# A third home for the fourth input tile, half in the expert-row ring and half in the arena, with staged ring hand-over and a faster projection pace

A Trainium2 kernel in raw Bass, reviewed for correctness before it was run.

## The reference

~~~python
import math
import jax, jax.numpy as jnp
from jax import lax
import numpy as np
D_MODEL = 1024
BATCH = 1
SEQ = 1024
DEPTH = 1
DEC_BATCH = 8
DEC_SEQ = 16
PAST_LEN = 256
CHUNK = 64
QBLOCK = 128
HEAD_DIM = 64
DIFF_HEADS = 8
DIFF_COMP = HEAD_DIM // 2
SB_HEADS = 8
DIFF_WIDTH = DIFF_HEADS * HEAD_DIM
SB_WIDTH = SB_HEADS * HEAD_DIM
MIX_WIDTH = DIFF_WIDTH + SB_WIDTH
IN_COLS = 3 * MIX_WIDTH
ROPE_THETA = 10000.0
NORM_EPS = 1e-6
SUBLN_EPS = 1e-5
PEER_HEADS = 8
PEER_KEYS = 128
N_EXPERTS = PEER_KEYS * PEER_KEYS
PEER_TOPK = 16
PEER_QDIM = 256
PEER_HALF = PEER_QDIM // 2
PEER_BLOCK = 128
PLE_DIM = 256
kernel_name = 'stream_diff_stickbreak_peer'
def _rmsnorm(x, g, eps=NORM_EPS):
    x32 = x.astype(jnp.float32)
    y = x32 * lax.rsqrt(jnp.mean(x32 * x32, axis=-1, keepdims=True) + eps)
    return (y * g.astype(jnp.float32)).astype(x.dtype)
def _rope(x, pos):
    d = x.shape[-1]
    inv = ROPE_THETA ** (-jnp.arange(0, d, 2, dtype=jnp.float32) / d)
    ang = pos.astype(jnp.float32)[:, None] * inv[None, :]
    cos = jnp.cos(ang)[None, :, None, :]
    sin = jnp.sin(ang)[None, :, None, :]
    x32 = x.astype(jnp.float32)
    x1, x2 = jnp.split(x32, 2, axis=-1)
    return jnp.concatenate([x1 * cos - x2 * sin, x1 * sin + x2 * cos], axis=-1).astype(x.dtype)
def _rope_diff(x, pos):
    b, s, h, _ = x.shape
    return _rope(x.reshape(b, s, h * 2, DIFF_COMP), pos).reshape(b, s, h, 2 * DIFF_COMP)
def _diff_attend(q, q_pos, k, v, k_pos, lam):
    b, nq, h, _ = q.shape
    nk = k.shape[1]
    qc = q.reshape(b, nq, h, 2, DIFF_COMP)
    kc = k.reshape(b, nk, h, 2, DIFF_COMP)
    s = jnp.einsum('bqhcd,bkhcd->bhcqk', qc, kc).astype(jnp.float32) * (DIFF_COMP ** -0.5)
    visible = (k_pos[None, :] // CHUNK) <= (q_pos[:, None] // CHUNK)
    s = jnp.where(visible, s, -jnp.inf)
    prob = jax.nn.softmax(s, axis=-1)
    w = prob[:, :, 0] - lam * prob[:, :, 1]
    return jnp.einsum('bhqk,bkhd->bqhd', w, v.astype(jnp.float32))
def _sb_attend(q, q_pos, k, v, k_pos):
    z = jnp.einsum('bqhd,bkhd->bhqk', q, k).astype(jnp.float32) * (HEAD_DIM ** -0.5)
    earlier = k_pos[None, :] < q_pos[:, None]
    log_keep = jnp.where(earlier, jax.nn.log_sigmoid(-z), 0.0)
    log_keep_after = lax.cumsum(log_keep, axis=3, reverse=True) - log_keep
    wts = jnp.where(earlier, jnp.exp(jax.nn.log_sigmoid(z) + log_keep_after), 0.0)
    return jnp.einsum('bhqk,bkhd->bqhd', wts, v.astype(jnp.float32))
def _sweep(fn, q, q_pos):
    b, nq = q.shape[:2]
    if nq <= QBLOCK:
        return fn(q, q_pos)
    nb = nq // QBLOCK
    qb = q.reshape((b, nb, QBLOCK) + q.shape[2:]).swapaxes(0, 1)
    pb = q_pos.reshape(nb, QBLOCK)
    ob = lax.map(lambda args: fn(args[0], args[1]), (qb, pb))
    return ob.swapaxes(0, 1).reshape((b, nq) + ob.shape[3:])
def _peer(c, w_query, sub_keys, expert_u, expert_v):
    t = c.shape[0]
    q = (c @ w_query).reshape(t, PEER_HEADS, 2, PEER_HALF)
    s = jnp.einsum('thpd,pnd->thpn', q, sub_keys).astype(jnp.float32)
    s1, i1 = lax.top_k(s[:, :, 0], PEER_TOPK)
    s2, i2 = lax.top_k(s[:, :, 1], PEER_TOPK)
    cand = (s1[..., :, None] + s2[..., None, :]).reshape(t, PEER_HEADS, PEER_TOPK * PEER_TOPK)
    cidx = (i1[..., :, None] * PEER_KEYS + i2[..., None, :]).reshape(t, PEER_HEADS, PEER_TOPK * PEER_TOPK)
    top, sel = lax.top_k(cand, PEER_TOPK)
    idx = jnp.take_along_axis(cidx, sel, axis=-1)
    g = jax.nn.softmax(top, axis=-1)
    u = expert_u[idx]
    act = jax.nn.gelu(jnp.einsum('td,thkd->thk', c, u).astype(jnp.float32), approximate=False)
    coef = (g * act).astype(c.dtype)
    return jnp.einsum('thk,thkd->td', coef, expert_v[idx])
def _channel(c, w_query, sub_keys, expert_u, expert_v):
    b, s, d = c.shape
    t = b * s
    flat = c.reshape(t, d)
    if t > PEER_BLOCK and t % PEER_BLOCK == 0:
        blocks = flat.reshape(t // PEER_BLOCK, PEER_BLOCK, d)
        out = lax.map(lambda blk: _peer(blk, w_query, sub_keys, expert_u, expert_v), blocks).reshape(t, d)
    else:
        out = _peer(flat, w_query, sub_keys, expert_u, expert_v)
    return out.reshape(b, s, d)
def _mixers(a, pos, w_in, w_out, g_subln, lam, lam_init, cache):
    b, s, _ = a.shape
    proj = (a @ w_in).reshape(b, s, 6, DIFF_HEADS, HEAD_DIM)
    qd = _rope_diff(proj[:, :, 0], pos)
    kd = _rope_diff(proj[:, :, 1], pos)
    vd = proj[:, :, 2]
    qs = proj[:, :, 3]
    ks = proj[:, :, 4]
    vs = proj[:, :, 5]
    if cache is None:
        kd_all, vd_all, ks_all, vs_all = kd, vd, ks, vs
        k_pos = pos
    else:
        ck_d, cv_d, ck_s, cv_s = cache
        past = ck_d.shape[1]
        kd_all = jnp.concatenate([ck_d.astype(kd.dtype), kd], axis=1)
        vd_all = jnp.concatenate([cv_d.astype(vd.dtype), vd], axis=1)
        ks_all = jnp.concatenate([ck_s.astype(ks.dtype), ks], axis=1)
        vs_all = jnp.concatenate([cv_s.astype(vs.dtype), vs], axis=1)
        k_pos = jnp.concatenate([jnp.arange(past, dtype=jnp.int32), pos])
    diff = _sweep(lambda qb, pb: _diff_attend(qb, pb, kd_all, vd_all, k_pos, lam), qd, pos)
    diff = _rmsnorm(diff, g_subln, SUBLN_EPS) * (1.0 - lam_init)
    sb = _sweep(lambda qb, pb: _sb_attend(qb, pb, ks_all, vs_all, k_pos), qs, pos)
    heads = jnp.concatenate([diff.reshape(b, s, DIFF_WIDTH), sb.reshape(b, s, SB_WIDTH)], axis=-1).astype(a.dtype)
    return heads @ w_out, (kd, vd, ks, vs)
def setup_inputs(seed: int = 0) -> dict:
    key = jax.random.key(seed)
    ks = jax.random.split(key, 26)
    f32 = jnp.float32
    def nrm(k, shape, scale=1.0):
        return jax.random.normal(k, shape, f32) * scale
    def gain(k, shape):
        return 1.0 + 0.05 * jax.random.normal(k, shape, f32)
    kv_d = (DEPTH, DEC_BATCH, PAST_LEN, DIFF_HEADS, HEAD_DIM)
    kv_s = (DEPTH, DEC_BATCH, PAST_LEN, SB_HEADS, HEAD_DIM)
    return {
        'x_prompt': nrm(ks[0], (BATCH, SEQ, D_MODEL)),
        'x_sample': nrm(ks[1], (DEC_BATCH, DEC_SEQ, D_MODEL)),
        'cache_diff_k': nrm(ks[2], kv_d),
        'cache_diff_v': nrm(ks[3], kv_d),
        'cache_sb_k': nrm(ks[4], kv_s),
        'cache_sb_v': nrm(ks[5], kv_s),
        'p_prompt': nrm(ks[6], (DEPTH, BATCH, SEQ, PLE_DIM)),
        'p_sample': nrm(ks[7], (DEPTH, DEC_BATCH, DEC_SEQ, PLE_DIM)),
        'g_mix': gain(ks[8], (DEPTH, D_MODEL)),
        'w_in': nrm(ks[9], (DEPTH, D_MODEL, IN_COLS), D_MODEL ** -0.5),
        'lambda_q1': nrm(ks[10], (DEPTH, DIFF_COMP), 0.1),
        'lambda_k1': nrm(ks[11], (DEPTH, DIFF_COMP), 0.1),
        'lambda_q2': nrm(ks[12], (DEPTH, DIFF_COMP), 0.1),
        'lambda_k2': nrm(ks[13], (DEPTH, DIFF_COMP), 0.1),
        'g_subln': gain(ks[14], (DEPTH, HEAD_DIM)),
        'w_out': nrm(ks[15], (DEPTH, MIX_WIDTH, D_MODEL), MIX_WIDTH ** -0.5),
        'g_ffn': gain(ks[16], (DEPTH, D_MODEL)),
        'w_query': nrm(ks[17], (DEPTH, D_MODEL, PEER_HEADS * PEER_QDIM), D_MODEL ** -0.5),
        'sub_keys': nrm(ks[18], (DEPTH, 2, PEER_KEYS, PEER_HALF), PEER_HALF ** -0.5),
        'expert_u': nrm(ks[19], (DEPTH, N_EXPERTS, D_MODEL), D_MODEL ** -0.5),
        'expert_v': nrm(ks[20], (DEPTH, N_EXPERTS, D_MODEL), PEER_HEADS ** -0.5),
        'g_ple': gain(ks[21], (DEPTH, D_MODEL)),
        'w_pgate': nrm(ks[22], (DEPTH, D_MODEL, D_MODEL), D_MODEL ** -0.5),
        'w_ple': nrm(ks[23], (DEPTH, PLE_DIM, D_MODEL), PLE_DIM ** -0.5),
        'g_final': gain(ks[24], (D_MODEL,)),
    }
def reference(x_prompt, x_sample, cache_diff_k, cache_diff_v, cache_sb_k, cache_sb_v, p_prompt, p_sample,
              g_mix, w_in, lambda_q1, lambda_k1, lambda_q2, lambda_k2, g_subln, w_out, g_ffn, w_query,
              sub_keys, expert_u, expert_v, g_ple, w_pgate, w_ple, g_final):
    def run(x, p, pos, caches):
        h = x
        rows = []
        for i in range(DEPTH):
            lam_init = 0.8 - 0.6 * math.exp(-0.3 * i)
            lam = (jnp.exp(jnp.sum(lambda_q1[i].astype(jnp.float32) * lambda_k1[i].astype(jnp.float32)))
                   - jnp.exp(jnp.sum(lambda_q2[i].astype(jnp.float32) * lambda_k2[i].astype(jnp.float32)))
                   + lam_init)
            cache_i = None if caches is None else tuple(c[i] for c in caches)
            a = _rmsnorm(h, g_mix[i])
            mixed, new_rows = _mixers(a, pos, w_in[i], w_out[i], g_subln[i], lam, lam_init, cache_i)
            h = h + mixed
            h = h + _channel(_rmsnorm(h, g_ffn[i]), w_query[i], sub_keys[i], expert_u[i], expert_v[i])
            gate = jax.nn.sigmoid((_rmsnorm(h, g_ple[i]) @ w_pgate[i]).astype(jnp.float32)).astype(h.dtype)
            h = h + (p[i] @ w_ple[i]) * gate
            rows.append(new_rows)
        y = _rmsnorm(h, g_final)
        stacked = tuple(jnp.stack([r[j] for r in rows]) for j in range(4))
        return y, stacked
    pos_prompt = jnp.arange(x_prompt.shape[1], dtype=jnp.int32)
    past = cache_diff_k.shape[2]
    pos_sample = past + jnp.arange(x_sample.shape[1], dtype=jnp.int32)
    y_prompt, (dk_p, dv_p, sk_p, sv_p) = run(x_prompt, p_prompt, pos_prompt, None)
    y_sample, (dk_s, dv_s, sk_s, sv_s) = run(x_sample, p_sample, pos_sample,
                                             (cache_diff_k, cache_diff_v, cache_sb_k, cache_sb_v))
    return (y_prompt, y_sample, dk_p, dv_p, sk_p, sv_p, dk_s, dv_s, sk_s, sv_s)
_drawn_inputs = setup_inputs
def setup_inputs(seed=0):
    import zlib
    import numpy as np
    out = dict(_drawn_inputs(seed))
    spreads = {}
    factors = {'lambda_q2': 200.0, 'g_ple': 7.068}
    for name, (base, spread) in spreads.items():
        noise = np.random.default_rng([zlib.crc32(name.encode()), seed]).standard_normal(out[name].shape)
        drawn = base * np.exp(spread * noise) if base else spread * noise
        out[name] = __import__('jax').numpy.asarray(drawn.astype(out[name].dtype))
    for name, factor in factors.items():
        out[name] = (out[name] * factor).astype(out[name].dtype)
    return out
~~~

## The kernel before

This version passed the check below.

Parts that the change does not touch are left out, as marked.

~~~python
from contextlib import ExitStack
import concourse.bass as bass
from concourse import mybir
F32 = mybir.dt.float32
U32 = mybir.dt.uint32
ALU = mybir.AluOpType
ACT = mybir.ActivationFunctionType
AX = mybir.AxisListType
P = 128
D = 1024
KC = D // P
W = 512
TP = 8
T = TP + 1
EPS = 1e-6
QD, KD, VD, QS, KS, VS = range(6)
TURNED = {QD: 0, KD: 1, QS: 2, KS: 3}
def stage_semaphores(nc, ctx):
    taken = []
    def clear():
        nc.clear_and_free_semaphores(taken)
        nc.all_engine_barrier()
    def sem(name):
        taken.append(nc.alloc_semaphore(name))
        return taken[-1]
    ctx.callback(clear)
    return sem
HEADS, TOP, SIDE = 8, 16, 128
ROWS = HEADS * TOP
STEPS = HEADS * T
U_RING, V_RING, DIAGS = 4, 8, 4
B, S, PAST = 8, 16, 256
KEYS = PAST + S
SAMPLE_ROWS = 80
SLOT = SAMPLE_ROWS // (B + 2)
EARLY = 3
USES = 12
GROUP_OF = {2: QD, 3: KD, 5: QS, 7: KS, 8: VD, 10: VS}
TURN_OF = {4: QD, 6: KD, 9: QS, 11: KS}
AHEAD = 2
FIRST_ATTENDED, FIRST_ROUTED = 12, 80
PACE = ((-ROWS, 27), (-64, 52), (-60, 53), (-51, 54), (-38, 54), (0, 58), (10, 75), (FIRST_ROUTED - 6, 2 * USES * T))
QUARTERS = 4
def vector_rows(step):
    e, s = divmod(step, HEADS)
    if 0 < step < 5:
        return tuple(range(15))
    if step < 8:
        return ((1, 3, 5, 7, 9, 11, 13), (5, 11), ())[step - 5] if step else ()
    if step == STEPS:
        return (1, 3, 5, 7, 9, 11, 13)
    if e == TP:
        return (1, 3, 5, 8, 11, 13) if s == 0 else (7, 8, 10, 11, 13, 14) if s == 1 else (1, 3, 5, 7, 9, 11, 13)
    if e == TP - 1 and 0 < s < 6:
        return (7, 9, 10, 11, 13, 14) if s == 1 else (1, 2, 4, 5, 7, 8, 10, 11, 13, 14)
    if e == TP - 1 and s >= 6:
        return (6, 13)
    if s == 0:
        return (2, 5, 8, 11, 14)
    if s == 1:
        return (7, 9, 11, 12, 14) if e > 4 else (7, 9, 11, 14)
    if s < 4:
        return (2, 5, 8, 11, 14) if e > 4 else (2, 6, 10, 14)
    return ((2, 6, 10, 14), (2, 6, 10, 13), (6, 13), ())[s - 4]
def attend_and_sum_experts(nc, const, ins, qk_turned, new_rows, heads, summed, y):
    with ExitStack() as ctx:
        def sb(name, shape, dt=F32):
            return ctx.enter_context(nc.sbuf_tensor(name, shape, dt))
        def psum(name, shape):
            return ctx.enter_context(nc.psum_tensor(name, shape, F32))
        sem = stage_semaphores(nc, ctx)
# ... lines 72 to 85 left out
        u_ring = sb("u_ring", [P, U_RING, D])
        v_ring = sb("v_ring", [P, V_RING, D])
        u_rows = [u_ring[:, n, :] for n in range(U_RING)]
        v_rows = [v_ring[:, n, :] for n in range(V_RING)]
        c_rows = [sb(f"c_rows{n}", [P, D]) for n in range(2)]
        rope_tab = c_rows[1][:, 0:48 * T].rearrange("p (t c) -> p t c", c=48)
# ... lines 92 to 110 left out
        arena = sb("arena", [P, 9, D])
        def place(n, size=D, at=0):
            return arena[:, n:n + -(-(at + size) // D), :].rearrange("p a n -> p (a n)")[:, at:at + size]
        kd, ks, vd, vs = (place(n).rearrange("p (j k) -> p j k", k=P) for n in range(4))
        prob = [place(4 + n) for n in range(4)]
        wT = place(8)
        quarters = [place(7, 2 * P, at=2 * P * n).rearrange("p (j k) -> p j k", k=P) for n in range(4)]
        narrow = [place(5, 2 * P, at=2 * P * n) for n in range(4)]
        narrow_wT = sb("narrow_wT", [P, 2 * P])
        def keys_and_values(i):
# ... lines 121 to 127 left out
        def weights_turned(i):
            return narrow_wT if i == 1 else wT
        query = place(1).rearrange("p (a n) -> p a n", n=W)
        x, gain = place(2), place(3)
        scores = place(2, 2 * D).rearrange("p (m n) -> p m n", n=SIDE)
        spare = place(4, 2 * D).rearrange("p (m n) -> p m n", n=SIDE)
        work = place(4)
        inT = place(6).rearrange("p (k n) -> p k n", n=P)
        keys = inT[:, 0:2, :]
        top, pos, posf, picked_at = (place(7, 2 * ROWS, at=2 * ROWS * n) for n in range(4))
        top = top.rearrange("p (m a) -> p m a", a=TOP)
        pos = pos.bitcast(U32).rearrange("p (m a) -> p m a", a=TOP)
        posf = posf.rearrange("p (m a) -> p m a", a=TOP)
        picked = picked_at.rearrange("p (s h k) -> p s h k", s=2, k=TOP)
        val = place(6, ROWS).rearrange("p (h k) -> p h k", k=TOP)
        sel = place(6, ROWS, at=ROWS).bitcast(U32).rearrange("p (h k) -> p h k", k=TOP)
        part = place(6, 2 * ROWS, at=2 * ROWS).bitcast(U32).rearrange("p (s h k) -> p s h k", s=2, k=TOP)
        partf = place(6, 2 * ROWS, at=4 * ROWS).rearrange("p (s h k) -> p s h k", s=2, k=TOP)
        expo = place(6, ROWS, at=6 * ROWS).rearrange("p (h k) -> p h k", k=TOP)
        queryT = place(8).rearrange("p (a n) -> p a n", n=W)
        lent = w_out[:, :, :].rearrange("p k n -> p (k n)")
        cached = [[lent[:, D * (2 * u + kind):D * (2 * u + kind + 1)].rearrange("p (j n) -> p j n", n=W)
# ... lines 150 to 157 left out
        s_stick = qd[:, :, :].rearrange("p a n -> p (a n)")[:, 0:KEYS]
        s_qT, s_newT = (place(n).rearrange("p (a c n) -> p a c n", a=2, c=4) for n in range(2))
        taken_by_samples = place(2, 7 * D)
        kT = taken_by_samples[:, 0:8 * KEYS].rearrange("p (a c n) -> p a c n", a=2, c=4)
        s_at = 8 * KEYS
        s_queries = taken_by_samples[:, s_at:s_at + 3 * W].rearrange("p (j c n) -> p j c n", j=3, c=4)
        s_at += 3 * W
        s_prob = taken_by_samples[:, s_at:s_at + 2 * KEYS].rearrange("p (c n) -> p c n", n=KEYS)
        s_at += 2 * KEYS
        s_wT = taken_by_samples[:, s_at:s_at + 6 * P].rearrange("p (a n) -> p a n", a=2)
        s_at += 6 * P
        s_own = taken_by_samples[:, s_at:s_at + 2 * W].rearrange("p (a n) -> p a n", a=2)
        s_at += 2 * W
        s_out = taken_by_samples[0:S, s_at:s_at + D]
        stat = sb("rstat", [P, 4, 8])
        fstat = sb("fstat", [P, 2, 4])
        sum_ps = psum("sum_ps", [P, D])
        z_ps = psum("z_ps", [P, 2, D])
        group_ps = psum("group_ps", [P, W])
        out_ps = psum("out_ps", [P, W])
        turn_ps, acc_ps = z_ps[:, 0, :], z_ps[:, 1, :].rearrange("p (a n) -> p a n", n=W)
        qT_ps, score_ps = group_ps, out_ps
        s_k_ps, s_mix_ps = z_ps[:, 0, 0:W], z_ps[:, 0, W:2 * W]
        s_score_ps = (z_ps[:, 1, 0:KEYS], z_ps[:, 1, W:W + KEYS], group_ps[:, 0:KEYS])
        s_turn_ps = s_fold_ps = out_ps
        gate_ps, ple_ps = z_ps[:, 0, :], z_ps[:, 1, :]
        def z_at(i, c):
            return z_ps[:, 1, c % 2 * W:c % 2 * W + 2 * P] if i == 1 else z_ps[:, c % 2, 0:(i + 1) * P]
        class Home:
            pass
        early, late = Home(), Home()
        early.x, early.a_turned, early.gain = v_rows[0], v_rows[1], v_rows[2]
        early.rows, early.turned = v_ring[:, 3:6, :], v_rows[7]
        late.x, late.a_turned, late.gain = place(0), place(1), place(8)
        late.rows, late.turned = arena[:, 2:5, :], place(6)
        for home in (early, late):
            home.aT = home.a_turned.rearrange("p (k n) -> p k n", n=P)
            home.rows = home.rows.rearrange("p a n -> p (a n)").rearrange("p (g n) -> p g n", n=W)
            home.turned = home.turned.rearrange("p (c n) -> p c n", n=W)
        vectors = narrow_wT[:, 0:P].rearrange("p (a d) -> p a d", d=64)
        lambda_sums = p_stat[:, 5:7]
        ident_in = sem("ident_in")
        masks_in = sem("masks_in")
        lambdas_in = sem("lambdas_in")
        filled = sem("filled")
        lambdas_summed = sem("lambdas_summed")
        lambdas_raised = sem("lambdas_raised")
        def home_of(t):
            return early if t < EARLY else late
        p_tables_in = sem("p_tables_in")
        p_gain_in = sem("p_gain_in")
        w_in_sem = [sem(f"w_landed{g}") for g in range(6)]
        p_x_in = sem("p_x_in")
        p_mean_done = sem("p_mean_done")
        p_rstd_done = sem("p_rstd_done")
        a_done = sem("a_done")
        projected = sem("projected")
        aT_done = sem("aT_done")
        rot_done = sem("rot_done")
        rows_done = [sem(f"rows_done{k}") for k in range(6)]
        turned_done = [sem(f"turned_done{k}") for k in range(4)]
        rows_out = [sem(f"rows_out{k}") for k in range(6)]
        turned_out = [sem(f"turned_out{k}") for k in range(4)]
        piece_in = [sem(f"piece_in{n}") for n in range(U_RING)]
        piece_used = sem("piece_used")
        tables_in = sem("rtables_in")
        out_w_in = sem("out_w_in")
        query_w_in = sem("query_w_in")
        x_in = sem("rx_in")
        mix_in = sem("mix_in")
        keys_turned = sem("keys_turned")
        keys_done = sem("keys_done")
        self_done = sem("rself_done")
        act_self_done = sem("act_self_done")
        mean_done = sem("rmean_done")
        rstd_done = sem("rrstd_done")
        mix_done = sem("mix_done")
        turned = sem("rturned")
        inT_done = sem("inT_done")
        acc_done = sem("acc_done")
# ... lines 238 to 329 left out
        work_of = [0]
        for h in range(2 * USES * T):
            work_of.append(work_of[-1] + (5 if h // 2 % USES in GROUP_OF else 1))
        def halves_by(r):
            for (a, first), (z, last) in zip(PACE, PACE[1:]):
                if r < z:
                    done = work_of[first] * (z - a) + (work_of[last] - work_of[first]) * max(r - a, 0)
                    return max(h for h in range(first, last + 1) if work_of[h] * (z - a) <= done)
            return 2 * USES * T
        def choices_made(t):
            return t + QUARTERS
# ... lines 341 to 349 left out
        def route_at(e, k):
            if e == TP - 1:
                return ROWS * e + SAMPLE_ROWS + (ROWS - SAMPLE_ROWS) * k // 64
            if e == 0:
                return FIRST_ROUTED + (ROWS - FIRST_ROUTED) * k // 64
            return ROWS * e + 64 + k
        @block.sync
        def _(sp):
            sp.dma_start(early.x, ins["x_all"][0:P, :]).then_inc(p_x_in, 16)
            sp.dma_start(const.ident, ins["identity"]).then_inc(ident_in, 16)
            sp.dma_start(early.gain, bass.AP(ins["g_mix"].tensor, 0, [[0, P], [1, D]])).then_inc(p_gain_in, 16)
            for g in (QD, KD, QS, KS, VD, VS):
                sp.dma_start(w_in[:, :, g * W:(g + 1) * W],
                             ins["w_in"][:, g * W:(g + 1) * W].rearrange("(k p) n -> p k n", p=P)
# ... lines 364 to 381 left out
            def load_tokens(i):
                sp.dma_start(x, ins["x_all"][i * P:(i + 1) * P, :]).then_inc(x_in, 16)
                sp.dma_start(gain, bass.AP(ins["g_ffn"].tensor, 0, [[0, P], [1, D]])).then_inc(x_in, 16)
            def load_w_out():
                sp.dma_start(w_out, ins["w_out"].rearrange("(k p) n -> p k n", p=P)).then_inc(out_w_in, 16)
# ... lines 387 to 396 left out
            def load_keys(i, m):
# ... lines 398 to 400 left out
                if n == 0:
                    sp.wait_ge(turned_out[0], 16)
                    sp.wait_ge(turned_out[1], 16)
                if i == 1 and m == 0:
                    sp.wait_ge(gates_done, choices_made(0))
# ... lines 406 to 414 left out
                if n == 0:
                    sp.wait_ge(turned_out[2], 16)
                    sp.wait_ge(turned_out[3], 16)
                sp.dma_start(ks_home[:, 0:i + 1, :], qk_turned[3, m, :, 0:i + 1, :]).then_inc(ks_in, 16)
                for a in range(2):
                    sp.dma_start(qs[a * 64:(a + 1) * 64, a, :], qk_turned[2, m, a * 64:(a + 1) * 64, i, :]
                                 ).then_inc(ks_in, 16)
            def load_values(i, m):
# ... lines 423 to 425 left out
                vd_home, vs_home = keys_and_values(i)[2:4]
                for v, kind, landed, over in ((vd_home, VD, vd_in, 4 * n - 2), (vs_home, VS, vs_in, 4 * n)):
                    if m:
                        sp.wait_ge(out_done, over)
                    if n == 0:
                        sp.wait_ge(rows_out[kind], 16)
                    sp.dma_start(v[:, 0:i + 1, :], new_rows[kind][0:(i + 1) * P, m * P:(m + 1) * P]
                                 .rearrange("(j p) d -> p j d", p=P)).then_inc(landed, 16)
# ... lines 434 to 442 left out
            def load_cached_values(b):
                for kind, (name, rows) in enumerate((("cache_diff_v", VD), ("cache_sb_v", VS))):
                    if b:
                        sp.wait_ge(s_mixed, 2 * (b - 1) + kind + 1)
                    sp.dma_start(values[kind][:, 0:2, :], ins[name][b].rearrange("(j p) n -> p j n", p=P)
                                 ).then_inc(s_values_in[kind], 16)
                    sp.dma_start(values[kind][0:S, 2, :], new_rows[rows][TP * P + b * S:TP * P + (b + 1) * S, :]
                                 ).then_inc(s_values_in[kind], 16)
            def store_sample(b):
# ... lines 452 to 463 left out
            sp.wait_ge(scored, 4)
            sp.dma_start(late.gain, bass.AP(ins["g_mix"].tensor, 0, [[0, P], [1, D]])).then_inc(p_gain_in, 16)
            for m in range(4):
                load_keys(1, m)
                load_values(1, m)
            sp.wait_ge(projected, USES * TP + 11)
            load_w_out()
            load_w_query()
            for k in (KD, VD, KS, VS):
                sp.wait_ge(rows_out[k], 16 * T)
            for n in range(4):
                sp.wait_ge(turned_out[n], 16 * T)
            sp.wait_ge(out_done, 16 + 16)
            load_tokens(1)
# ... lines 478 to 532 left out
            for u in range(2):
                sp.wait_ge(y_out[u], 16 * (TP // 2 + 1 - u))
        @block.gpsimd
        def _(pool):
            def power(t, n):
                width = (8, 1)[n]
                pool.wait_ge(mean_done, 2 * t + (n + 1))
                nc.gpsimd.tensor_tensor(stat[:, 2, 0:width], stat[:, 1, 0:width],
                                        const.minus_half.broadcast_to((P, width)), ALU.pow).then_inc(rstd_done, 1)
            def gather_u(r):
                e, at = divmod(r, ROWS)
                if e == 0 and at % (ROWS // QUARTERS) == 0:
                    pool.wait_ge(idx_done, at // (ROWS // QUARTERS) + 1)
                elif at == 0:
                    pool.wait_ge(idx_done, choices_made(e))
                if r >= U_RING:
                    pool.wait_ge(u_used, r - U_RING + 1)
                pool.indirect_dma_start(u_rows[r % U_RING][:, :], None, ins["expert_u"],
                                        bass.IndirectOffsetOnAxis(ap=idx_tile[:, e % 2, at:at + 1], axis=0)
                                        ).then_inc(u_in[r % U_RING], 16)
            def gather_v(g):
                e, at = divmod(g, ROWS)
                old = g - V_RING
                if g == 0:
                    for k in (KD, VD, KS, VS):
                        pool.wait_ge(rows_out[k], 16 * EARLY)
                    for n in range(4):
                        pool.wait_ge(turned_out[n], 16 * EARLY)
                    pool.wait_ge(p_mean_done, EARLY + 1)
                if old >= 0 and on_vector[old]:
                    pool.wait_ge(v_added, by_vector[old + 1])
                elif old >= 0:
                    pool.wait_ge(v_used, by_tensor[old + 1])
                pool.indirect_dma_start(v_rows[g % V_RING][:, :], None, ins["expert_v"],
                                        bass.IndirectOffsetOnAxis(ap=idx_tile[:, e % 2, at:at + 1], axis=0)
                                        ).then_inc(v_in[g % V_RING], 16)
            def power_input(t):
                pool.wait_ge(p_mean_done, t + 1)
                nc.gpsimd.tensor_tensor(p_stat[:, 2:3], p_stat[:, 1:2], const.minus_half, ALU.pow).then_inc(p_rstd_done, 1)
            row = [-ROWS]
            def go(end):
                for r in range(row[0], end):
                    if r >= 0:
                        gather_u(r)
                    if r >= TOP:
                        gather_v(r - TOP)
                    for t in range(2, T):
                        if halves_by(r - U_RING) // 2 <= USES * (t - 1) + 4 < halves_by(r - U_RING + 1) // 2:
                            power_input(t)
                row[0] = max(row[0], end)
            nc.gpsimd.memset(qd[:, :, :], 0.0).then_inc(cleared, 1)
            nc.gpsimd.memset(qs[:, :, :], 0.0).then_inc(cleared, 1)
            pool.wait_ge(filled, 1)
            power_input(0)
            power_input(1)
            for e in range(-1, TP):
                go(route_at(e, 2) + U_RING)
                power(e + 1, 0)
                go(route_at(e, 10) + U_RING)
                power(e + 1, 1)
            def root(n, count):
                pool.wait_ge(f_mean_done, count)
                nc.gpsimd.tensor_tensor(fstat[:, n, 2:3], fstat[:, n, 1:2], const.minus_half, ALU.pow
                                        ).then_inc(f_rstd_done, 1)
# ... lines 597 to 611 left out
        def _(pe):
            def project(h):
                q, half = divmod(h, 2)
                t, j = divmod(q, USES)
                home = home_of(t)
                bank = (sum_ps[:, :] if t < EARLY else z_ps[:, 0, :])[:, q % 2 * W:(q % 2 + 1) * W]
                if q >= 2 and half == 0:
                    wait_taken(q - 2)
                if j < 2:
                    if half == 0:
                        pe.wait_ge(a_done, t + 1)
                    for k in range(4 * j + 2 * half, 4 * j + 2 * half + 2):
                        mm = nc.tensor.transpose(bank[:, k % 4 * P:(k % 4 + 1) * P], home.x[:, k * P:(k + 1) * P],
                                                 const.ident)
                elif j in GROUP_OF:
# ... lines 627 to 630 left out
                    for k in range(4 * half, 4 * half + 4):
                        mm = nc.tensor.matmul(bank, home.aT[:, k, :], w_in[:, k, g * W:(g + 1) * W],
                                              start=(k == 0), stop=(k == KC - 1))
                else:
# ... lines 635 to 637 left out
                    for c in (2 * half, 2 * half + 1):
                        mm = nc.tensor.transpose(bank[:, c * P:(c + 1) * P], home.rows[:, kind, c * P:(c + 1) * P],
                                                 const.ident)
                if half:
                    mm.then_inc(projected, 1)
            def wait_taken(q):
                t, j = divmod(q, USES)
                if j < 2:
                    pe.wait_ge(aT_done, 2 * t + j + 1)
# ... lines 647 to 665 left out
            def turn(src, ready, t, n):
                pe.wait_ge(*ready)
                for k in range(KC):
                    mm = nc.tensor.transpose(turn_ps[:, k * P:(k + 1) * P], src[:, k * P:(k + 1) * P], const.ident)
                mm.then_inc(turned, 1)
            def product(weights, half, bank):
                for k in range(KC):
# ... lines 673 to 713 left out
            def add_rows(step, first=0, end=TOP):
                for g in range((step - 1) * TOP + first, (step - 1) * TOP + end):
# ... lines 716 to 719 left out
                    for half in range(2):
                        mm = nc.tensor.matmul(sum_ps[:, half * W:(half + 1) * W], diag[:, by_tensor[g] % DIAGS, :],
                                              v_rows[g % V_RING][:, half * W:(half + 1) * W],
                                              start=False, stop=(g % ROWS == ROWS - 1), skip_group_check=True)
                    mm.then_inc(v_used, 1)
# ... lines 725 to 1036 left out
        def _(act):
# ... lines 1038 to 1042 left out
            def take_turned(t, n):
                act.wait_ge(turned, 2 * t + n + 1)
                if t == 1 and n == 0:
                    act.wait_ge(turned_out[2], 16 * T)
                    act.wait_ge(turned_out[3], 16 * T)
                nc.scalar.copy(inT[:, :, :].rearrange("p k n -> p (k n)"), turn_ps).then_inc(inT_done, 1)
            def take_query(t, g):
# ... lines 1050 to 1069 left out
            def spread(step, first=0, end=TOP):
                if step > 0 and first == 0:
                    act.wait_ge(coef_done, step)
                for g in range((step - 1) * TOP + first, (step - 1) * TOP + end):
                    if step <= 0 or on_vector[g]:
                        continue
                    j = by_tensor[g]
                    if j >= DIAGS:
                        act.wait_ge(v_used, j - DIAGS + 1)
                    nc.scalar.mul(diag[:, j % DIAGS, :], const.ident,
                                  coef[:, (step - 1) % 2, g % TOP:g % TOP + 1]).then_inc(diag_done, 1)
            def take_input(t, j):
                act.wait_ge(projected, USES * t + j + 1)
                if t == EARLY:
                    act.wait_ge(query_turned, 4)
                nc.scalar.copy(home_of(t).aT[:, 4 * j:4 * j + 4, :].rearrange("p k n -> p (k n)"),
                               input_bank(USES * t + j)).then_inc(aT_done, 1)
                if j and t + 1 < T:
                    if t + 1 == EARLY:
                        act.wait_ge(z_done, 24)
                    act.dma_start(home_of(t + 1).x, ins["x_all"][(t + 1) * P:(t + 2) * P, :]).then_inc(p_x_in, 16)
            def input_bank(q):
                return (sum_ps[:, :] if q < USES * EARLY else z_ps[:, 0, :])[:, q % 2 * W:(q % 2 + 1) * W]
            def store_rows(t, kind):
                act.wait_ge(rows_done[kind], t + 1)
                act.dma_start(new_rows[kind][t * P:(t + 1) * P, :], home_of(t).rows[:, kind, :]).then_inc(rows_out[kind], 16)
            def take_group(t, j):
                kind = GROUP_OF[j]
                act.wait_ge(projected, USES * t + j + 1)
                if t == EARLY:
                    act.wait_ge(gates_done, choices_made(0))
                if t and kind != QS:
                    act.wait_ge(rows_out[kind], 16 * t)
                nc.scalar.mul(home_of(t).rows[:, kind, :], input_bank(USES * t + j), 0.125 if kind == QS else 1.0
                              ).then_inc(rows_done[kind], 1)
                if kind != QS:
                    store_rows(t, kind)
            def take_turn(t, j):
                n = TURNED[TURN_OF[j]]
                act.wait_ge(projected, USES * t + j + 1)
                if t == EARLY:
                    act.wait_ge(gates_done, choices_made(0))
                if n >= 2:
                    act.wait_ge(turned_out[n - 2], 16 * t + 16)
                elif t:
                    act.wait_ge(turned_out[n + 2], 16 * t)
                nc.scalar.mul(home_of(t).turned[:, n % 2, :], input_bank(USES * t + j), 32 ** -0.5 if n == 0 else 1.0
                              ).then_inc(turned_done[n], 1)
                act.wait_ge(turned_done[n], t + 1)
                act.dma_start(qk_turned[n, :, :, t, :].rearrange("c p k -> p c k"),
                              home_of(t).turned[:, n % 2, :].rearrange("p (c k) -> p c k", k=P)).then_inc(turned_out[n], 16)
                if n == 1:
                    store_rows(t, KD)
            use_done = [0]
            def take_to(end):
                for q in range(use_done[0], end):
                    t, j = divmod(q, USES)
                    if j < 2:
                        take_input(t, j)
                    elif j in TURN_OF:
                        take_turn(t, j)
                    elif j > 3:
                        take_group(t, j)
                use_done[0] = max(use_done[0], end)
            spread_done = [0]
            def spread_to(end):
                for r in range(spread_done[0], end):
                    spread(r // TOP, r % TOP, r % TOP + 1)
                spread_done[0] = max(spread_done[0], end)
            row = [-ROWS]
# ... lines 1140 to 1386 left out
        def _(dve):
# ... lines 1388 to 1402 left out
            def add_row(g):
                step, j = g // TOP + 1, by_vector[g]
                dve.wait_ge(v_in[g % V_RING], (g // V_RING + 1) * 16)
                dve.wait_ge(coef_done, step)
                weight, row = coef[:, (step - 1) % 2, g % TOP:g % TOP + 1], v_rows[g % V_RING][:, :]
                if j == by_vector[g // ROWS * ROWS]:
                    if g >= ROWS:
                        dve.wait_ge(sum_stored, 16 * (g // ROWS))
                    nc.vector.tensor_scalar(acc[:, :], row, weight, None, ALU.mult).then_inc(v_added, 1)
                else:
                    dve.wait_ge(v_added, j)
                    nc.vector.scalar_tensor_tensor(acc[:, :], row, weight, acc[:, :],
                                                   ALU.mult, ALU.add).then_inc(v_added, 1)
            def rows(step, first=0, end=TOP):
                for k in range(first, end if step >= 0 else first):
                    dot(step * TOP + k)
# ... lines 1419 to 1432 left out
            def square_heads(t):
# ... lines 1434 to 1437 left out
                if t == 1:
                    for k in (KS, VS):
                        dve.wait_ge(rows_out[k], 16 * T)
                diff = mix[:, 0:W]
                chain(nc.vector.tensor_tensor(work[:, 0:W], diff, diff, ALU.mult))
# ... lines 1443 to 1463 left out
            def norm_tokens(t):
                dve.wait_ge(rstd_done, 2 * t + 2)
                nc.vector.scalar_tensor_tensor(c_rows[t % 2][:, :], mix[:, :], stat[:, 2, 0:1], gain,
                                               ALU.mult, ALU.mult).then_inc(c_done, 1)
            def best(src, vals, first, end):
# ... lines 1469 to 1614 left out
                                               ALU.mult, ALU.subtract).then_inc(s_weights_done, 1)
            def break_sample_stick(b):
                z = s_score_ps[2]
                dve.wait_ge(s_log_done, b + 1)
                chain(nc.vector.scalar_tensor_tensor(s_soft, z, 0.0, s_soft, ALU.max, ALU.add))
                if b:
                    dve.wait_ge(s_w_turned, 2 * b)
                nc.vector.tensor_tensor_scan(s_stick[:, ::-1], s_soft[:, ::-1], const.zero.broadcast_to((P, KEYS)), 0.0,
                                             ALU.add, ALU.add).then_inc(s_scan_done, 1)
                dve.wait_ge(s_scan_done, b + 1)
                nc.vector.tensor_tensor(s_stick, z, s_stick, ALU.subtract).then_inc(s_expo_done, 1)
            def own_heads(b, kind):
                dve.wait_ge(s_mixed, 2 * b + kind + 1)
                if b:
                    dve.wait_ge(s_folded, 2 * b + kind - 1)
                nc.vector.tensor_tensor(s_own[:, kind, :], s_mix_ps, head_mask, ALU.mult).then_inc(s_own_done, 1)
            def square_input(t):
                home = home_of(t)
                dve.wait_ge(p_x_in, 16 * t + 16)
                for n in range(2):
                    half = home.x[:, n * W:(n + 1) * W]
                    chain(nc.vector.tensor_tensor_reduce(sines, half, half, 1.0, 0.0, ALU.mult, ALU.add,
                                                         p_stat[:, 3 + n:4 + n]))
                chain(nc.vector.tensor_scalar(p_stat[:, 0:1], p_stat[:, 3:4], 1.0 / D, EPS, ALU.mult, ALU.add))
                nc.vector.scalar_tensor_tensor(p_stat[:, 1:2], p_stat[:, 4:5], 1.0 / D, p_stat[:, 0:1],
                                               ALU.mult, ALU.add).then_inc(p_mean_done, 1)
            def norm_input(t):
                home = home_of(t)
                dve.wait_ge(p_rstd_done, t + 1)
                dve.wait_ge(p_gain_in, 16 if t < EARLY else 32)
                nc.vector.scalar_tensor_tensor(home.x, home.x, p_stat[:, 2:3], home.gain, ALU.mult, ALU.mult
                                               ).then_inc(a_done, 1)
            def rotate(t, j):
                kind, home = GROUP_OF[j], home_of(t)
                bank = (sum_ps[:, :] if t < EARLY else z_ps[:, 0, :])[:, j % 2 * W:(j % 2 + 1) * W]
                dve.wait_ge(projected, USES * t + j + 1)
                if t + j == 2:
                    dve.wait_ge(p_tables_in, 16)
                if t == EARLY:
                    dve.wait_ge(gates_done, choices_made(0))
                src = bank.rearrange("p (h c d) -> p h c d", c=2, d=16)
                out = sines.rearrange("p (h c d) -> p h c d", c=2, d=16)
                if t and kind == KD:
                    dve.wait_ge(rows_out[KD], 16 * t)
                nc.vector.tensor_tensor(home.rows[:, kind, :].rearrange("p (g d) -> p g d", d=16),
                                        bank.rearrange("p (g d) -> p g d", d=16),
                                        rope_tab[:, t:t + 1, 0:16].broadcast_to((P, 32, 16)), ALU.mult)
                for c in range(2):
                    sin = rope_tab[:, t:t + 1, 16 + 16 * c:32 + 16 * c].broadcast_to((P, 16, 16))
                    mm = nc.vector.tensor_tensor(out[:, :, c, :], src[:, :, 1 - c, :], sin, ALU.mult)
                mm.then_inc(rot_done, 1)
                dve.wait_ge(rot_done, 2 * t + j - 1)
                nc.vector.tensor_tensor(home.rows[:, kind, :], home.rows[:, kind, :], sines, ALU.add
                                        ).then_inc(rows_done[kind], 1)
                dve.wait_ge(rows_done[kind], t + 1)
            use_done = [0]
            def rotate_to(end):
                for q in range(use_done[0], end):
                    t, j = divmod(q, USES)
                    if j in (2, 3):
                        rotate(t, j)
                    if j == 4 and t + 1 < T:
                        square_input(t + 1)
                    if j == 8 and t + 1 < T:
                        norm_input(t + 1)
                use_done[0] = max(use_done[0], end)
            row = [-ROWS]
            def go(end):
                for r in range(row[0], end):
                    if r >= 0:
                        rows(r // TOP, r % TOP, r % TOP + 1)
                        if r % TOP == 0:
                            weigh(r // TOP)
# ... lines 1688 to 1891 left out
def shape_constants():
    import numpy as np
    pos = np.concatenate([np.arange(TP * P), np.tile(256 + np.arange(16), 8)]).astype(np.float32)
# ... lines 1895 to 1901 left out
    return {
        "rope": np.concatenate([cos, -sin, sin], axis=1).astype(np.float32),
        "steps16": np.tile(np.arange(16, dtype=np.float32), (P, 1)),
# ... lines 1905 to 1912 left out
HIDDEN = -1e30
LAMBDA_START = 0.8 - 0.6
class Const:
    pass
def place_constants(nc, ctx):
    c = Const()
    c.ident = ctx.enter_context(nc.sbuf_tensor("ident", [P, P], F32))[:, :]
    c.chunk_mask = ctx.enter_context(nc.sbuf_tensor("chunk_mask", [P, P], F32))[:, :]
    c.strict_mask = ctx.enter_context(nc.sbuf_tensor("strict_mask", [P, P], F32))[:, :]
    c.one = ctx.enter_context(nc.sbuf_tensor("one", [P, 1], F32))[:, :]
    c.zero = ctx.enter_context(nc.sbuf_tensor("zero", [P, 1], F32))[:, :]
    c.lam = ctx.enter_context(nc.sbuf_tensor("lam", [P, 1], F32))[:, :]
    c.minus_half = ctx.enter_context(nc.sbuf_tensor("minus_half", [P, 1], F32))[:, :]
    return c
def build(nc, ins, outs):
    with ExitStack() as ctx:
        const = place_constants(nc, ctx)
        qk_turned = nc.dram_tensor("qk_turned", (4, 4, P, T, P), F32, kind="Internal").ap()
        new_rows = {KD: outs["new_dk"], VD: outs["new_dv"], KS: outs["new_sk"], VS: outs["new_sv"]}
        heads = nc.dram_tensor("sample_heads", (P, D), F32, kind="Internal").ap()
        summed = nc.dram_tensor("summed", (T, P, D), F32, kind="Internal").ap()
        attend_and_sum_experts(nc, const, ins, qk_turned, new_rows, heads, summed, outs["y"])
def kernel(**inputs):
# ... lines 1936 to 1938 left out
    from concourse.bass_utils import run_bass_kernel_spmd as _run
    def rows(*names):
        return _np.concatenate([_np.asarray(inputs[n]).reshape(-1, inputs[n].shape[-1]) for n in names])
    arrays = {
        "x_all": rows("x_prompt", "x_sample"),
        "p_all": rows("p_prompt", "p_sample"),
        "lambdas": _np.concatenate([_np.asarray(inputs[n]) for n in
                                    ("lambda_q1", "lambda_q2", "lambda_k1", "lambda_k2")]),
# ... lines 1947 to 1956 left out
    ins = {n[:-3]: nc.dram_tensor(n, a.shape, _mybir.dt.from_np(a.dtype), kind="ExternalInput").ap()
           for n, a in arrays.items()}
    outs = {n: nc.dram_tensor(n, (T * P, D if n == "y" else W), _mybir.dt.float32, kind="ExternalOutput").ap()
# ... lines 1960 to 1968 left out
~~~

## The change

The fourth tile of input projections used to wait for the first tile's routing, because its rows lived in arena space that the routing still used. The change gives that tile a home of its own: `x` and the turned activations stay in arena places 0 and 1, while the gain, the projected rows and the turned heads stay in `v_ring`. `PACE` then moves its projections earlier, and the wait on `gates_done` moves to the tile after it. `gather_v` takes over the ring one slot at a time, each slot after the tile's last use of it.

~~~diff
--- before.py
+++ after.py
@@ -38,9 +38,10 @@
 GROUP_OF = {2: QD, 3: KD, 5: QS, 7: KS, 8: VD, 10: VS}
 TURN_OF = {4: QD, 6: KD, 9: QS, 11: KS}
 AHEAD = 2
 FIRST_ATTENDED, FIRST_ROUTED = 12, 80
-PACE = ((-ROWS, 27), (-64, 52), (-60, 53), (-51, 54), (-38, 54), (0, 58), (10, 75), (FIRST_ROUTED - 6, 2 * USES * T))
+PACE = ((-ROWS, 27), (-64, 52), (-60, 53), (-51, 54), (-38, 54), (0, 58), (4, 66), (7, 74), (10, 82),
+        (FIRST_ROUTED - 6, 2 * USES * T))
 QUARTERS = 4
 def vector_rows(step):
     e, s = divmod(step, HEADS)
     if 0 < step < 5:
@@ -184,14 +185,16 @@
         def z_at(i, c):
             return z_ps[:, 1, c % 2 * W:c % 2 * W + 2 * P] if i == 1 else z_ps[:, c % 2, 0:(i + 1) * P]
         class Home:
             pass
-        early, late = Home(), Home()
+        early, between, late = Home(), Home(), Home()
         early.x, early.a_turned, early.gain = v_rows[0], v_rows[1], v_rows[2]
         early.rows, early.turned = v_ring[:, 3:6, :], v_rows[7]
         late.x, late.a_turned, late.gain = place(0), place(1), place(8)
         late.rows, late.turned = arena[:, 2:5, :], place(6)
-        for home in (early, late):
+        between.x, between.a_turned, between.gain = place(0), place(1), v_rows[2]
+        between.rows, between.turned = v_ring[:, 3:6, :], v_rows[7]
+        for home in (early, between, late):
             home.aT = home.a_turned.rearrange("p (k n) -> p k n", n=P)
             home.rows = home.rows.rearrange("p a n -> p (a n)").rearrange("p (g n) -> p g n", n=W)
             home.turned = home.turned.rearrange("p (c n) -> p c n", n=W)
         vectors = narrow_wT[:, 0:P].rearrange("p (a d) -> p a d", d=64)
@@ -202,9 +205,9 @@
         filled = sem("filled")
         lambdas_summed = sem("lambdas_summed")
         lambdas_raised = sem("lambdas_raised")
         def home_of(t):
-            return early if t < EARLY else late
+            return early if t < EARLY else between if t == EARLY else late
         p_tables_in = sem("p_tables_in")
         p_gain_in = sem("p_gain_in")
         w_in_sem = [sem(f"w_landed{g}") for g in range(6)]
         p_x_in = sem("p_x_in")
@@ -558,8 +561,22 @@
                         pool.wait_ge(rows_out[k], 16 * EARLY)
                     for n in range(4):
                         pool.wait_ge(turned_out[n], 16 * EARLY)
                     pool.wait_ge(p_mean_done, EARLY + 1)
+                if g == 2:
+                    pool.wait_ge(p_mean_done, EARLY + 2)
+                if g == 3:
+                    pool.wait_ge(turned_out[0], 16 * (EARLY + 1))
+                    pool.wait_ge(rows_out[KD], 16 * (EARLY + 1))
+                if g == 4:
+                    pool.wait_ge(rows_out[VD], 16 * (EARLY + 1))
+                    pool.wait_ge(turned_out[2], 16 * (EARLY + 1))
+                if g == 5:
+                    for k in (KS, VS):
+                        pool.wait_ge(rows_out[k], 16 * (EARLY + 1))
+                if g == 7:
+                    for n in range(4):
+                        pool.wait_ge(turned_out[n], 16 * (EARLY + 1))
                 if old >= 0 and on_vector[old]:
                     pool.wait_ge(v_added, by_vector[old + 1])
                 elif old >= 0:
                     pool.wait_ge(v_used, by_tensor[old + 1])
@@ -1095,9 +1112,9 @@
                 act.dma_start(new_rows[kind][t * P:(t + 1) * P, :], home_of(t).rows[:, kind, :]).then_inc(rows_out[kind], 16)
             def take_group(t, j):
                 kind = GROUP_OF[j]
                 act.wait_ge(projected, USES * t + j + 1)
-                if t == EARLY:
+                if t == EARLY + 1:
                     act.wait_ge(gates_done, choices_made(0))
                 if t and kind != QS:
                     act.wait_ge(rows_out[kind], 16 * t)
                 nc.scalar.mul(home_of(t).rows[:, kind, :], input_bank(USES * t + j), 0.125 if kind == QS else 1.0
@@ -1106,9 +1123,9 @@
                     store_rows(t, kind)
             def take_turn(t, j):
                 n = TURNED[TURN_OF[j]]
                 act.wait_ge(projected, USES * t + j + 1)
-                if t == EARLY:
+                if t == EARLY + 1:
                     act.wait_ge(gates_done, choices_made(0))
                 if n >= 2:
                     act.wait_ge(turned_out[n - 2], 16 * t + 16)
                 elif t:
@@ -1640,18 +1657,18 @@
                                                ALU.mult, ALU.add).then_inc(p_mean_done, 1)
             def norm_input(t):
                 home = home_of(t)
                 dve.wait_ge(p_rstd_done, t + 1)
-                dve.wait_ge(p_gain_in, 16 if t < EARLY else 32)
+                dve.wait_ge(p_gain_in, 16 if t <= EARLY else 32)
                 nc.vector.scalar_tensor_tensor(home.x, home.x, p_stat[:, 2:3], home.gain, ALU.mult, ALU.mult
                                                ).then_inc(a_done, 1)
             def rotate(t, j):
                 kind, home = GROUP_OF[j], home_of(t)
                 bank = (sum_ps[:, :] if t < EARLY else z_ps[:, 0, :])[:, j % 2 * W:(j % 2 + 1) * W]
                 dve.wait_ge(projected, USES * t + j + 1)
                 if t + j == 2:
                     dve.wait_ge(p_tables_in, 16)
-                if t == EARLY:
+                if t == EARLY + 1:
                     dve.wait_ge(gates_done, choices_made(0))
                 src = bank.rearrange("p (h c d) -> p h c d", c=2, d=16)
                 out = sines.rearrange("p (h c d) -> p h c d", c=2, d=16)
                 if t and kind == KD:
~~~

## The check

The check is the build for the chip, then a run in the instruction-level simulator with its race detector on. The run must end, and the outputs must be finite and agree with the reference within bounds. The ways it can end:

A. it passes
B. a data race: two accesses to the same memory (SBUF, PSUM or DRAM) that nothing orders, a PSUM bank conflict among them
C. a semaphore race: a wait that different increments can meet, or an increment or clear that is not ordered with a wait and can change what the wait sees
D. deadlock or hang: instructions wait on each other for ever, whether the build finds the cycle, the simulator stops, or the run times out
E. NaN or inf turns up in an output or on the way
F. wrong values: finite, but they differ from the reference by more than the check allows
G. a read of memory that was never written or still holds another tile's data, or an access out of bounds
H. the build refuses the kernel: no space, an operand or instruction that the hardware rules do not allow, or a check of the builder such as low-precision accumulation
I. the chip stops the program with an error

## The review, before the run

**Layout of the new home.** `between.rows` is `v_ring[:, 3:6, :]` viewed as six groups of 512. Slot 3 holds QD and KD, slot 4 holds VD and QS, and slot 5 holds KS and VS. Slot 2 is the gain and slot 7 the turned heads. Slots 0, 1 and 6 are not used by tile 3.

**Ring hand-over, `gather_v(g)` for g = 0..7, one slot each.**
- g = 0, 1: the old waits for three tiles cover `early.x` and `early.a_turned`. Safe.
- g = 2: `p_mean_done` at 5 comes from `square_input(4)`. That follows `norm_input(3)`, the last reader of the gain, on the same in-order engine. Safe.
- g = 3: QD is last read by the transposes of j = 4, and `turned_out[0]` at 64 follows them. KD is transposed at j = 6. Its store is issued only inside `take_turn`, after the wait on `projected`, so `rows_out[KD]` at 64 covers both readers. Safe.
- g = 4: VD is only stored. QS is transposed at j = 9, and `turned_out[2]` covers that. Safe.
- g = 5: the waits are `rows_out[KS]` and `rows_out[VS]` at 64. KS has two readers. Its store is issued at once in `take_group` at j = 7 (`if kind != QS: store_rows(t, kind)`). `TURN_OF` has `11: KS`, so TensorE reads `home.rows[:, KS, ...]` again at j = 11. The VS store belongs to j = 10 and follows only `projected` = 47; the KS transposes make it 48. Neither wait covers them.
- g = 7: all four `turned_out` at 64 are right for slot 7. This is also the first wait that covers the KS transposes, two gathers too late for slot 5.

**Can another path order g = 5?** `gather_v(5)` is issued at pool row 21, after `gather_u(21)`, which waits for `u_used` 18, that is `dot(17)`.
- From row 10 the pace is 406 units of work over 64 rows, about 6.34 a row. Use q = 47 (tile 3, j = 11) begins 44 units after row 10, so `halves_by(17)` = 94 and `halves_by(18)` = 100. Its halves 94 and 95 belong to about row 17.
- VectorE's next wait on `projected` is `rotate(4, 2)` at q = 50, around row 19, after `dot(17)`.
- `power_input(5)` is at about pool row 25.
- ScalarE issues the VS store before it waits for `projected` 48.

No visible chain reaches the pool. The only doubt is a hidden attention wait near row 17 that happens to order the two. The old kernel did not have this gap: g = 0 waited for every `turned_out`, and tile 3's rows were not in the ring.

**Arena.** Places 2 to 4 and 6 are first written by the late home at tile 4. `rotate`, `take_group` and `take_turn` all wait for `gates_done` there. Places 0 and 1 keep their `z_done` 24 and `query_turned` 4 waits. Safe.

**Tile 2 to tile 3 in the same slots.** Stored groups wait for `rows_out[kind]` at 16·t, and the turned halves wait for their partner's `turned_out`. QS and QD writes follow `projected` of tile 3, after tile 2's transposes. Safe.

**Gain.** `norm_input(3)` waits for `p_gain_in` 16. The second gain load is issued after `scored` 4, long after the first landed, so the count cannot be met by the wrong DMA.

**PSUM.** Tile 3 uses `z_ps[:, 0]`, now from about row 7 rather than 9. The visible routing uses of that space end in turns that TensorE itself waited for. The first tile's later routing uses `group_ps`, `out_ps` and `z_ps[:, 1]`.

**Deadlock.** `power_input(3)` stays at pool row 3 and `norm_input(3)` moves to about VectorE row 3. `power_input(4)` is at pool row 13 and needs `square_input(4)` from about row 9. The new gather waits fall at pool rows 18 to 23 and need work of row 18 or earlier. No cycle found.

**Shapes and numerics.** Views match the early home, and the arithmetic is unchanged.

**Least trust:** the `g == 5` waits, which leave out `turned_out[3]`. The gather into `v_rows[5]` and the TensorE read of KS are unordered.

A 12%, B 78%, C 2%, D 4%, E 0.5%, F 2%, G 1%, H 0.3%, I 0.2%
Forecast: B

## The result

The version failed with a data race.

~~~text
RaceCondition: Single-core race (core 0)
WRITE(v_ring) without proper synchronization with prior op READ(v_ring) which is PE instruction #475, but this WRITE is only synchronized with PE instructions through #474. The current op is SDMA packets on SWDGE queue 0 (qPoolDynamic) engines 0,1,2,3,4,5,6,7,8,9,10,11,12,13,14,15 (#27 on engine 0).
Prior Instruction I-10856 :  PE Matmult wait:S[rows_done4]>=4 out=[dt.float32@z_ps_set+512:[[2048, 128], [1, 128]]] in=[dt.float32@ident_set:[[128, 128], [1, 128]], dt.float32@v_ring_set+5120:[[8192, 128], [1, 128]]] start_tensor_calc=True stop_tensor_calc=True is_transpose=True tile_size=(128, 128) tile_position=(0, 0) 
Current Instruction I-924 :  PL DMACopy out=[dt.float32@v_ring_set+5120:[[8192, 128], [1, 1024]]] in=[dt.float32@expert_v_in_set:[[1024, 16384], [1, 1024]], dt.uint32@idx_tile_set+5:[[256, 128], [1, 1]], R[Pool_last_index_922]] queue=qPoolDynamic mode=Copy oob_is_err=True cce_op=AluOpType.bypass single_packet=False ant_dge_precooked=False  update:S[v_in5]+=16
~~~

## The repair

A later version passed the same check. Against the failing version:

~~~diff
--- before.py
+++ after.py
@@ -33,19 +33,19 @@
 KEYS = PAST + S
 SAMPLE_ROWS = 80
 SLOT = SAMPLE_ROWS // (B + 2)
 EARLY = 3
 USES = 12
 GROUP_OF = {2: QD, 3: KD, 5: QS, 7: KS, 8: VD, 10: VS}
 TURN_OF = {4: QD, 6: KD, 9: QS, 11: KS}
 AHEAD = 2
 FIRST_ATTENDED, FIRST_ROUTED = 12, 80
-PACE = ((-ROWS, 27), (-64, 52), (-60, 53), (-51, 54), (-38, 54), (0, 58), (4, 66), (7, 74), (10, 82),
+PACE = ((-ROWS, 27), (-64, 52), (-60, 53), (-51, 54), (-38, 54), (0, 58), (4, 66), (7, 74), (10, 78),
         (FIRST_ROUTED - 6, 2 * USES * T))
 QUARTERS = 4
 def vector_rows(step):
     e, s = divmod(step, HEADS)
     if 0 < step < 5:
         return tuple(range(15))
     if step < 8:
         return ((1, 3, 5, 7, 9, 11, 13), (5, 11), ())[step - 5] if step else ()
     if step == STEPS:
@@ -567,18 +567,19 @@
                 if g == 3:
                     pool.wait_ge(turned_out[0], 16 * (EARLY + 1))
                     pool.wait_ge(rows_out[KD], 16 * (EARLY + 1))
                 if g == 4:
                     pool.wait_ge(rows_out[VD], 16 * (EARLY + 1))
                     pool.wait_ge(turned_out[2], 16 * (EARLY + 1))
                 if g == 5:
                     for k in (KS, VS):
                         pool.wait_ge(rows_out[k], 16 * (EARLY + 1))
+                    pool.wait_ge(turned_out[3], 16 * (EARLY + 1))
                 if g == 7:
                     for n in range(4):
                         pool.wait_ge(turned_out[n], 16 * (EARLY + 1))
                 if old >= 0 and on_vector[old]:
                     pool.wait_ge(v_added, by_vector[old + 1])
                 elif old >= 0:
                     pool.wait_ge(v_used, by_tensor[old + 1])
                 pool.indirect_dma_start(v_rows[g % V_RING][:, :], None, ins["expert_v"],
                                         bass.IndirectOffsetOnAxis(ap=idx_tile[:, e % 2, at:at + 1], axis=0)
~~~

## Which parts matter

Each of these was run through the same check:

- only the part of the repair at lines 42 to 42 (from `PACE = ((-ROWS, 27), (-64, 52), (-60, 53), (-51, 54), (-38, 54), (0, 5`) of the failing version: failed with a data race, as before
- only the part of the repair at lines 576 to 576 (from `if g == 7:`) of the failing version: deadlocked ("DeadlockException: Deadlock detected! / simulate(): machine quiescent with 41 timeline(s) still parked — deadlock: /   core 0 I-11449: parked on DeviceAcquire { device: Engine { engine: PE, component: WAIT_STAGE }, role: OTHER, parts: DeviceParts { mask: 65535, mode: 0 } }")

## Why

**The fault.** `gather_v(5)` fills slot 5 of `v_ring` under these two waits:

`for k in (KS, VS):`
`    pool.wait_ge(rows_out[k], 16 * (EARLY + 1))`

In the new `between` home, slot 5 holds the KS and VS rows of tile 3. The KS rows have two readers: the store to `new_rows`, and the TensorE transposes of use j = 11 (`11: KS` in `TURN_OF`). `take_group` issues the KS store as soon as the rows are written at j = 7 (`if kind != QS:` then `store_rows(t, kind)`), so `rows_out[KS]` at 64 says nothing of the transposes. The VS store belongs to j = 10, so `rows_out[VS]` at 64 reaches TensorE only as far as `projected` = 3·12 + 10 + 1 = 47. The KS transposes raise it to 48.

**The message agrees.**
- The offset 5120 is 5·1024, the start of slot 5. The first 512 columns there are KS.
- The reader waits for `rows_done4` at 4; KS is 4, and tile 3 is the fourth tile.
- Its output at `z_ps` 512 is the odd bank, which is q = 47. It takes the first 128 columns, so it is the c = 0 transpose of that use.
- The writer takes its indices from `idx_tile` column 5 and raises `v_in5`, so g = 5.

The write is ordered after TensorE only through #474, and the read is #475. That fits a chain ending at `projected` 47.

KD shows the contrast. `take_turn` stores it when n = 1, after the wait on the use that transposed it. So `rows_out[KD]` covers both of its readers and the g = 3 waits are enough.

**The repair.** The line that cures the race is `pool.wait_ge(turned_out[3], 16 * (EARLY + 1))` under `g == 5`. Semaphore `turned_out[3]` rises by 16 a tile, so 64 means that the fourth tile's turned KS has been stored. ScalarE issues that store after `turned_done[3]`, which follows its wait on `projected` 48, which follows all four transposes. This is a true ordering of reader before writer. The failing version already had this wait, but under `g == 7`, two gathers too late for slot 5.

**The runs of parts.** The slower pace alone, `(10, 78)` in place of `(10, 82)`, still races, so it does not cure this fault. The new wait alone ends in a deadlock, with a TensorE instruction parked for its wait stage. Both together pass. Both lines are therefore needed, for different reasons.

With `(10, 82)`, the work at row 10 is 242 and it grows by 406/64 a row. All of tile 3's halves (work 288) are first allowed at `halves_by(18)`, which already lets in 100 halves, four of them tile 4's. With `(10, 78)` the work is 230 and grows by 418/64. Then `halves_by(19)` is 96 exactly, and tile 4's first halves are let in at `halves_by(20)`, two rows later than with the fast pace.

**What is not settled.** The cycle behind the deadlock cannot be traced. The row loop of TensorE is left out, those of ScalarE and VectorE break off at their heads, and the message names one parked instruction without its wait. The new wait may close a cycle with the fast pace by stopping the Pool queue at row 21. Or the fast pace may deadlock by itself, with the race reported first. The fast pace with all the KS waits moved elsewhere was not run.

## On a chip

It could do harm on a chip: the expert row gathered into slot 5 may overwrite the KS rows before TensorE has transposed them, and `qk_turned` would then hold wrong keys for tile 3, and nothing in the printed code would report it. That rests on the code and on the Trainium skill's architecture page, which says that engines run in parallel, are ordered only by semaphores, and that unsynchronised access to the same memory is a real hazard. Whether real timing would let the gather land early was not run.

## The review in hindsight

The review named the buffer, the gather, the reader and the missing semaphore before the run, and chose the right letter. The deciding step was to list the readers of each ring slot, not just its store: "KS has two readers." It then put numbers to the two waits: "The VS store belongs to j = 10 and follows only `projected` = 47; the KS transposes make it 48." The tool's message fits the same boundary. It also looked for another path into the Pool queue before settling on the race.

The weak part is the deadlock paragraph: "The new gather waits fall at pool rows 18 to 23 and need work of row 18 or earlier. No cycle found." By that argument, a wait on `turned_out[3]` at row 21 would also be harmless, since it needs the same work. The run with that wait added and the pace unchanged deadlocked; whether the reviewed version would deadlock by itself was not seen, because the race stopped it first. Comparing row numbers did not show that the fast pace left room for the missing wait. The loops that would show the cycle are left out.

## What to carry to other kernels

When a buffer is handed over slot by slot, list every reader and writer of each slot, on every engine, and find waits that together follow all of them; a "stored" semaphore does not cover another engine that reads the same rows later. The same kind of semaphore can cover one group and not the next: here the KD store is issued after its transposes and the KS store before them. After adding a missing wait to an in-order queue, run the whole schedule again, because here the kernel with the right wait deadlocked at one pace and passed at a slower one.
